# A change to a kernel

A Trainium2 kernel in raw Bass. Each change is traced through the code before it is run; then its result is given, and at the end why.

## The inputs

From the reference program:

~~~python
D_MODEL = 1024
BATCH = 1
SEQ = 1024
DEPTH = 1
DEC_BATCH = 1
DEC_SEQ = 32
PAST_LEN = 2048
CHUNK = 64
D_MIX = D_MODEL
D_MLSTM = D_MIX // 2
N_MLSTM_HEADS = 4
DH = D_MLSTM // N_MLSTM_HEADS
D_POOL = D_MIX - D_MLSTM
POOL_WINDOWS = (2, 4, 8, 16)
N_POOL_GROUPS = len(POOL_WINDOWS)
D_POOL_GROUP = D_POOL // N_POOL_GROUPS
POOL_STATE = max(POOL_WINDOWS) - 1
D_IN = 4 * D_MLSTM + 2 * N_MLSTM_HEADS + D_POOL
N_EXPERT_GROUPS = 4
EXPERTS_PER_GROUP = 4
N_EXPERTS = N_EXPERT_GROUPS * EXPERTS_PER_GROUP
TOP_K_INNER = 2
D_EXPERT = 512
EPS = 1e-6
M_INIT = -1e30
kernel_name = "hymba_mlstm_multipool_hiermoe_stream_step"
_drawn_inputs = setup_inputs
def setup_inputs(seed: int = 0) -> dict:
    key = jax.random.key(seed)
    ks = jax.random.split(key, 24)
    f32 = jnp.float32
    H = N_MLSTM_HEADS
    def nrm(k, shape, scale):
        return jax.random.normal(k, shape, f32) * scale
    b_gates = jnp.concatenate([nrm(ks[8], (DEPTH, H), 0.1),
                               jnp.linspace(3.0, 6.0, H, dtype=f32)[None, :] + nrm(ks[9], (DEPTH, H), 0.1)], axis=-1)
    return {
        'x_prompt': nrm(ks[0], (BATCH, SEQ, D_MODEL), 1.0),
        'x_sample': nrm(ks[1], (DEC_BATCH, DEC_SEQ, D_MODEL), 1.0),
        'state_mlstm_C': nrm(ks[2], (DEPTH, DEC_BATCH, H, DH, DH), 0.05),
        'state_mlstm_n': nrm(ks[3], (DEPTH, DEC_BATCH, H, DH), 0.05),
        'state_mlstm_m': nrm(ks[4], (DEPTH, DEC_BATCH, H), 1.0),
        'cache_pool': nrm(ks[5], (DEPTH, DEC_BATCH, POOL_STATE, D_POOL), 1.0),
        'norm1_g': 1.0 + nrm(ks[6], (DEPTH, D_MODEL), 0.02),
        'w_in': nrm(ks[7], (DEPTH, D_MODEL, D_IN), D_MODEL ** -0.5),
        'b_gates': b_gates,
        'mh_norm_g': 1.0 + nrm(ks[10], (DEPTH, D_MLSTM), 0.02),
        'pool_w': nrm(ks[11], (DEPTH, N_POOL_GROUPS, D_POOL_GROUP, D_POOL_GROUP), D_POOL_GROUP ** -0.5),
        'pool_scale': 1.0 + nrm(ks[12], (DEPTH, D_POOL), 0.1),
        'w_out': nrm(ks[13], (DEPTH, D_MIX, D_MODEL), D_MIX ** -0.5),
        'norm2_g': 1.0 + nrm(ks[14], (DEPTH, D_MODEL), 0.02),
        'w_router_group': nrm(ks[15], (DEPTH, D_MODEL, N_EXPERT_GROUPS), D_MODEL ** -0.5),
        'b_router_group': nrm(ks[16], (DEPTH, N_EXPERT_GROUPS), 0.01),
        'w_router_expert': nrm(ks[17], (DEPTH, D_MODEL, N_EXPERTS), D_MODEL ** -0.5),
        'b_router_expert': nrm(ks[18], (DEPTH, N_EXPERTS), 0.01),
        'w_gate': nrm(ks[19], (DEPTH, N_EXPERTS, D_MODEL, D_EXPERT), D_MODEL ** -0.5),
        'w_up': nrm(ks[20], (DEPTH, N_EXPERTS, D_MODEL, D_EXPERT), D_MODEL ** -0.5),
        'w_down': nrm(ks[21], (DEPTH, N_EXPERTS, D_EXPERT, D_MODEL), D_EXPERT ** -0.5),
        'norm_f_g': 1.0 + nrm(ks[22], (D_MODEL,), 0.02),
    }
def setup_inputs(seed=0):
    import zlib
    import numpy as np
    out = dict(_drawn_inputs(seed))
    spreads = {}
    factors = {'mh_norm_g': 3.517,
     'b_router_group': 5.02,
     'b_router_expert': 25.015,
     'norm_f_g': 8.017,
     'norm2_g': 3.296}
    for name, (base, spread) in spreads.items():
        noise = np.random.default_rng([zlib.crc32(name.encode()), seed]).standard_normal(out[name].shape)
        drawn = base * np.exp(spread * noise) if base else spread * noise
        out[name] = jnp.asarray(drawn.astype(out[name].dtype))
    for name, factor in factors.items():
        out[name] = (out[name] * factor).astype(out[name].dtype)
    return out
~~~

## The kernel

This version passes the check below. Parts that the changes do not touch are left out, as marked.

~~~python
import concourse.bass as bass
from concourse import mybir
from contextlib import ExitStack
def hymba_step(nc, x_prompt, x_sample, state_C, state_n, state_m, cache_pool, norm1_g, w_in, b_gates,
               mh_norm_g, pool_w, pool_scale, w_out, norm2_g, w_rg, b_rg, w_re, b_re,
               w_gate, w_up, w_down, norm_f_g,
               y_prompt, y_sample, C_prompt, n_prompt, m_prompt, pool_prompt,
               C_sample, n_sample, m_sample, pool_sample):
    F32, I32, U32 = mybir.dt.float32, mybir.dt.int32, mybir.dt.uint32
    ALU, ACT, AX = mybir.AluOpType, mybir.ActivationFunctionType, mybir.AxisListType
    P = 128
    D = x_prompt.shape[2]
# ... lines 13 to 18 left out
    NE, FE = w_gate.shape[1], w_gate.shape[3]
    EG = w_rg.shape[2]
    EPG = NE // EG
    EPS = 1e-6
    M_INIT = -1e30
    KD = D // P
    KF = FE // P
    NT = SEQ // P + 1
    LAST = NT - 1
    DECP = 1
    TILE = [0, NT - 1] + list(range(1, NT - 1))
    ROWS = [DEC if t == DECP else P for t in range(NT)]
    START = [TILE[t] * P for t in range(NT)]
# ... lines 32 to 35 left out
    NP, RP, NQ = 5, 30, 4
    BLOCK = NP * RP
# ... lines 38 to 47 left out
    NR = EG + NE
# ... lines 49 to 51 left out
    ids_d = nc.dram_tensor("ids_d", [TABLE, 2], F32).ap()
# ... lines 53 to 57 left out
    with ctx:
        def sb(name, shape, dt=F32):
            return ctx.enter_context(nc.sbuf_tensor(name, shape, dt))
# ... lines 61 to 68 left out
        xbuf = sb("xbuf", [P, 4, D])
# ... lines 70 to 96 left out
        iof = sb("iof", [P, 64])
# ... lines 98 to 109 left out
        brt = sb("brt", [P, NR])
# ... lines 111 to 115 left out
        sm = sb("sm", [P, 96])
# ... lines 117 to 129 left out
        rt = sb("rt", [P, 160])
        oh = sb("oh", [P, NT, 3, NE])
        cnt = sb("cnt", [P, NE])
        slotf = sb("slotf", [P, 2, NT])
        fs = sb("fs", [P, 5, NT + 2])
# ... lines 135 to 140 stand in the diff
        place_of = sb("place_of", [P, NP, RP])
        NEAR = 4096.0
        szv = sb("szv", [P, NE])
        tab = sA[0:1, :, :].rearrange("p h t -> p (h t)")[:, 0:(NB + 1 - NE) * NE].rearrange("p (j e) -> p j e", e=NE)
        cube = dexp[:, :, :].rearrange("p h t -> p (h t)").rearrange("p (a e f) -> p a e f", a=2, e=NE)
# ... lines 146 to 151 left out
        off = 2 * KD * FE + KF * D
# ... lines 153 to 171 left out
        assert off + KD * NP * 32 <= 15 * D
        PICKED = (LAST - 1, LAST)
        xp = [win[:, (15 + i) * D:(16 + i) * D].rearrange("p (k f) -> p k f", k=KD) for i in range(2)]
        xg1 = win[:, 17 * D:17 * D + NP * PIECE].rearrange("p (a d) -> p a d", a=NP)
        pick = [win[:, 19 * D + i * BLOCK:19 * D + (i + 1) * BLOCK].rearrange("p (a i) -> p a i", a=NP) for i in range(2)]
        PICKB = ((2, 0, 3), (3, 3, 6), (0, 6, 8))
        yb = [win[:, t * D:(t + 1) * D] for t in range(NT)]
        fb = [win[:, (15 + i) * D:(16 + i) * D] for i in range(2)]
        fy = [win[:, (17 + i) * D:(18 + i) * D] for i in range(2)]
        scrap = win[:, 19 * D:20 * D]
# ... lines 182 to 206 left out
        S = {n: sem(n) for n in names}
# ... lines 208 to 216 left out
        xp_ready, pick_ready, picked = sem("xp_ready"), sem("pick_ready"), sem("picked")
# ... lines 218 to 244 left out
        def h2_bank(t, n):
            return (turn_a(t), turn_b(t))[n] if t == LAST - 1 else n
# ... lines 247 to 249 left out
        def after(eng, name, count):
            eng.wait_ge(S[name], count)
# ... lines 252 to 254 left out
        def _(sp):
            def load_x(t):
                src = x_prompt[0, START[t]:START[t] + P, :] if t != DECP else x_sample[0, :, :]
                sp.dma_start(xbuf[0:ROWS[t], t % 4, :], src).then_inc(x_in[t % 4], 16)
# ... lines 259 to 265 left out
            def small(dst, src):
                sp.dma_start(dst, src, allow_slow_non_contiguous=True).then_inc(S["small_in"], 16)
# ... lines 268 to 274 left out
            def late(dst, src):
                sp.dma_start(dst, src, allow_slow_non_contiguous=True).then_inc(S["late_in"], 16)
# ... lines 277 to 287 left out
            for rows in (h2_d, z_d):
                sp.dma_start(rows[TOK, :].rearrange("(p n) -> p n", p=P), wr[:, 0, NR:NR + D // P]).then_inc(S["ids_zeroed"], 16)
            load_x(3)
            def load_gate_up(e, half):
                for n, (dst, src) in enumerate(((wg, w_gate), (wu, w_up))):
                    sp.dma_start(dst[:, half * KH:(half + 1) * KH, :],
                                 src[0, bass.ds(e, 1), :, :].rearrange(
# ... lines 295 to 301 left out
            def spread_a(t):
# ... lines 303 to 307 left out
                sp.dma_start(dexp[0:R, :, 0:R], ab_d[t % 2, :, 0:R].unsqueeze(0).broadcast_to([R, H, R])
                             ).then_inc(S["ab_in"], 16)
            spread_a(0)
            for t in range(NT):
# ... lines 312 to 320 left out
                after(sp, "x1_ready", 2 * (t + 1))
                for q in range(NQ):
                    sp.dma_start(z_d[START[t]:START[t] + R, q * PIECE:(q + 1) * PIECE].rearrange("p (m i) -> p m i", m=KD),
                                 xbuf[0:R, t % 4, :].rearrange("p (m q i) -> p m q i", m=KD, q=NQ)[:, :, q, :]
                                 ).then_inc(S["x1_stored"], 16)
                after(sp, "xn2_ready", t + 1)
                if t == PICKED[0]:
                    after(sp, "h2_filled", 16)
# ... lines 329 to 335 stand in the diff
            after(sp, "out_done", NT)
            for half in range(2):
# ... lines 338 to 354 left out
            sp.dma_start(nfg, norm_f_g.rearrange("(a d) -> a d", a=1).broadcast_to([P, D])).then_inc(nf_in, 16)
# ... lines 356 to 360 left out
        def _(pool):
            step = [0]
            def link(ins):
                step[0] += 1
                ins.then_inc(S["pool_step"], 1)
                pool.wait_ge(S["pool_step"], step[0])
# ... lines 367 to 371 left out
            link(g.memset(empty[:, :, 0], float(NQ * TOK)))
# ... lines 373 to 403 left out
            def pool_mean(t):
# ... lines 405 to 426 left out
                g.tensor_tensor(dlt[:, :, 0:R], dlt[:, :, 0:R], cur[:, :, HIST:HIST + R],
                                ALU.subtract).then_inc(S["dlt_ready"], 1)
# ... lines 429 to 449 left out
            def load_ids(row):
                src = ids_d[bass.ds(row, 32 * NP), :].rearrange("(i a) n -> i (a n)", a=NP)
# ... lines 452 to 548 left out
            pieces = ids_d[bass.ds(last, BLOCK), :].rearrange("(i a) n -> a i n", a=NP)
            for a in range(NP):
                i, at = (0, a * RP) if a < NP - 1 else (1, 0)
                pool.dma_start(fid[at:at + RP, i, :], pieces[a]).then_inc(fid_in, 16)
# ... lines 553 to 567 left out
            for i, n in enumerate(FROWS):
                g.indirect_dma_start(out=fb[i][0:n, :], out_offset=None, in_=z_d, in_offset=bass.IndirectOffsetOnAxis(
                    ap=frow[0:n, i, 0:1].bitcast(U32), axis=0)).then_inc(base_in, 16)
# ... lines 571 to 592 left out
        def _(act):
            step = [0]
            def link(ins):
                step[0] += 1
                ins.then_inc(S["act_step"], 1)
                act.wait_ge(S["act_step"], step[0])
            a = nc.scalar
            def rsqrt_start(src, rows, c, n, scale, done):
                link(a.activation(sm[0:rows, c:c + n], src, ACT.Ln, bias=epst[0:rows, :], scale=scale))
                a.activation(sm[0:rows, c + n:c + 2 * n], sm[0:rows, c:c + n], ACT.Exp, scale=-0.5).then_inc(S[done], 1)
# ... lines 603 to 609 left out
            def v_out(t):
# ... lines 611 to 617 left out
                a.activation(vaug[0:R, b, :, 0:DH], bank(turn_a(t), R, H, DH), ACT.Copy).then_inc(S["v_ready"], 1)
# ... lines 619 to 637 left out
            def route_exps(t):
# ... lines 639 to 641 left out
                a.activation(rt[0:R, 30:31], rt[0:R, 29:30], ACT.Exp).then_inc(S["rexp"], 1)
# ... lines 643 to 650 left out
            def u_pair():
                after(act, "u_done", 2)
                for t in (0, DECP):
                    R, b = ROWS[t], t % 2
                    a.activation(ubuf[:, b, 0:3, HIST:HIST + R], pair_of(2, t, 0), ACT.Copy)
                    a.activation(ubuf[:, b, 3:4, HIST:HIST + R], pair_of(2, t, 1), ACT.Copy).then_inc(S["u_ready"], 1)
            def q_k(t):
                R, b = ROWS[t], t % 2
                after(act, "q_done", t + 1)
                a.activation(qT[:, b, :, 0:R], bank(turn_a(t), P, H, R), ACT.Copy).then_inc(S["q_ready"], 1)
                after(act, "k_done", t + 1)
                a.activation(kT[:, b, :, 0:R], bank(turn_b(t), P, H, R), ACT.Copy, scale=DH ** -0.5).then_inc(S["k_ready"], 1)
            def gates_u(t):
                R, b = ROWS[t], t % 2
                after(act, "gz_ready", t + 1)
                a.activation(sm[0:R, 60:64], sm[0:R, 56:60], ACT.Exp, scale=-1.0).then_inc(S["gexp"], 1)
                after(act, "gu1", t + 1)
                a.activation(sm[0:R, 68:72], sm[0:R, 64:68], ACT.Ln).then_inc(S["gln"], 1)
# ... lines 669 to 675 left out
                a.activation(ubuf[:, b, :, HIST:HIST + R], bank(turn_a(t), P, NG, R), ACT.Copy).then_inc(S["u_ready"], 1)
            def head_norm(t):
                R = ROWS[t]
                after(act, "hv_ready", t + 1)
                for h in range(H):
                    link(a.activation(nsb[0:R, h, 0:DH], isb[0:R, h, 0:DH], ACT.Square, accum_out=sm[0:R, 16 + h:17 + h]))
                rsqrt_start(sm[0:R, 16:20], R, 20, H, 1.0 / DH, "hs0")
# ... lines 683 to 690 left out
            def mix_a(t):
                R = ROWS[t]
                after(act, "hmt2_done", t + 1)
                a.activation(mixT[:, 0:H, 0:R], bank(4, P, H, R), ACT.Copy).then_inc(S["mixa_ready"], 1)
            def norm_2(t):
                R = ROWS[t]
                after(act, "x1_ready", 2 * t + 2)
                after(act, "xn2_ready", t)
# ... lines 699 to 707 stand in the diff
            norm_in(0)
            after(act, "consts", 1)
# ... lines 710 to 719 stand in the diff
                if i < NT:
                    if i != 2:
# ... lines 722 to 744 left out
            for n in range(2):
                last = a.activation(uout[:, n, :], B[4 + n][0:HIST, :], ACT.Copy)
            last.then_inc(S["ul_out"], 1)
            after(act, "nT_done", 1)
            a.activation(gt[:, :, :], B[6][0:H, 0:2 * P].rearrange("p (a b) -> p a b", a=2), ACT.Copy
# ... lines 750 to 756 left out
            for n, no in enumerate((n_prompt, n_sample)):
# ... lines 758 to 782 left out
            for n, group in enumerate(GROUPS):
# ... lines 784 to 790 left out
                if n == 1:
                    act.wait_ge(base_in, 16 * 2)
                    for i, rows in enumerate(FROWS):
                        a.activation(natural(fy[i], rows), quarters(fb[i], rows), ACT.Copy).then_inc(base_ready, 1)
            act.wait_ge(norm_ready, 1)
            for t in SHARED:
                a.activation(natural(yb[t], ROWS[t]), quarters(xa[t], ROWS[t]), ACT.Copy, scale=fs[0:ROWS[t], 3, t:t + 1]
                             ).then_inc(scaled, 1)
            for at, i in enumerate((1, 0)):
# ... lines 800 to 802 left out
            link(a.activation(fs[:, 1, NT:NT + 2], fs[:, 0, NT:NT + 2], ACT.Ln, bias=epst[:, :], scale=1.0 / D))
            a.activation(fs[:, 2, NT:NT + 2], fs[:, 1, NT:NT + 2], ACT.Exp, scale=-0.5).then_inc(fs1, 1)
        @block.vector
        def _(dve):
            step = [0]
            def link(ins):
                step[0] += 1
                ins.then_inc(S["dve_step"], 1)
                dve.wait_ge(S["dve_step"], step[0])
            v = nc.vector
            def wide(x, shape):
                return x.unsqueeze(2).broadcast_to(shape)
            def newton(rows, ss, y0, c, n, scale):
                t1, t2 = sm[0:rows, c:c + n], sm[0:rows, c + n:c + 2 * n]
                link(v.tensor_scalar(t1, ss, scale, EPS, ALU.mult, ALU.add))
                link(v.tensor_tensor(t2, y0, y0, ALU.mult))
                link(v.tensor_tensor(t2, t2, t1, ALU.mult))
                link(v.tensor_scalar(t2, t2, -0.5, 1.5, ALU.mult, ALU.add))
                link(v.tensor_tensor(t1, t2, y0, ALU.mult))
                return t1
            def norm_x(t):
                R = ROWS[t]
                after(dve, "rs0", t + 1)
                r = newton(R, sm[0:R, 0:1], sm[0:R, 2:3], 3, 1, 1.0 / D)
                after(dve, "xT_done", t)
                v.tensor_scalar(xn[0:R, :], xbuf[0:R, t % 4, :], r, None, ALU.mult).then_inc(S["xn_ready"], 1)
            def h_evac(t):
# ... lines 830 to 834 left out
                for n in range(2):
                    last = v.tensor_tensor(hT[:, 4 * n:4 * n + 4, c:c + R], bank(n, P, 4, R),
                                           wide(g1[:, 4 * n:4 * n + 4], [P, 4, R]), ALU.mult)
# ... lines 838 to 846 stand in the diff
            def sigmoid_o(t):
                R, b = ROWS[t], t % 2
# ... lines 849 to 862 left out
            def mix_start(t):
# ... lines 864 to 868 left out
                v.tensor_copy(dcy[:, :], B[0][:, 0:H]).then_inc(S["dcy_ready"], 1)
                after(dve, "kt_done", t + 1)
# ... lines 871 to 876 stand in the diff
            def partial_logits(t):
                R = ROWS[t]
                after(dve, "lo_done", t + 1)
                v.tensor_copy(lgT[:, 0:R], B[7][:, 0:R]).then_inc(S["lgT_ready"], 1)
            def logits(t):
                R = ROWS[t]
                after(dve, "lg_done", t + 1)
# ... lines 884 to 930 stand in the diff
                dve.wait_ge(xt_raw, NP)
                v.tensor_tensor(xgS.rearrange("p k a i -> p k (a i)"), xgS.rearrange("p k a i -> p k (a i)"),
                                wide(g2m[:, :], [P, KD, NP * 32]), ALU.mult).then_inc(base_scaled, 1)
            def first_rows():
                dve.wait_ge(base_scaled, 1)
                after(dve, "out_done", NT)
                for n, (b, k0, k1) in enumerate(PICKB):
                    dve.wait_ge(picked, n + 1)
                    for k in range(k0, k1):
                        at = B[b][:, (k - k0) * BLOCK:(k - k0 + 1) * BLOCK].rearrange("p (a i) -> p a i", a=NP)
                        v.scalar_tensor_tensor(out=xgT[:, k, :, 0:RP], in0=at, scalar=g2m[:, k:k + 1], in1=xgS[:, k, :, 0:RP],
                                               op0=ALU.mult, op1=ALU.add).then_inc(gx_ready, 1)
# ... lines 943 to 954 stand in the diff
                v.tensor_copy(slots[0:R, :, t:t + 1], slotf[0:R, :, t:t + 1]).then_inc(S["slot_ready"], 1)
            def numerators(t):
# ... lines 957 to 961 left out
                link(v.tensor_tensor(isb[0:R, 0:3, :], bank(4, R, 3, V1), wide(inter[:, 0:3], [R, 3, V1]), ALU.mult))
# ... lines 963 to 968 stand in the diff
                    last = v.scalar_tensor_tensor(out=st[:, h, :], in0=st[:, h, :], scalar=dcy[:, h:h + 1], in1=src,
                                                  op0=ALU.mult, op1=ALU.add)
                last.then_inc(S["state_ready"], 1)
            def gate_logs(t):
                R = ROWS[t]
                gz, az, e, u, lnu = (sm[0:R, c:c + n] for c, n in ((48, 8), (56, 4), (60, 4), (64, 4), (68, 4)))
                nd, ru = sm[0:R, 72:76], sm[0:R, 76:80]
# ... lines 976 to 982 left out
                link(v.scalar_tensor_tensor(out=nd, in0=u, scalar=1.0, in1=e, op0=ALU.subtract, op1=ALU.subtract))
# ... lines 984 to 986 left out
                link(v.tensor_tensor(nd, lnu, nd, ALU.subtract))
                v.scalar_tensor_tensor(out=glg[0:R, H:2 * H], in0=z, scalar=0.0, in1=nd, op0=ALU.min,
                                       op1=ALU.subtract).then_inc(S["gl_ready"], 1)
            def gate_read(t):
                R = ROWS[t]
                after(dve, "eo_ready", t + 1)
                if t == DECP:
                    v.tensor_tensor(sm[0:R, 48:56], B[turn_b(t)][3 * R:4 * R, DM // H - 3 * 2:DM // H + 2],
# ... lines 995 to 997 left out
                v.tensor_tensor(sm[0:R, 48:56], B[turn_g(t)][0:R, DM - OG:OG], bgt[0:R, :], ALU.add).then_inc(S["g_read"], 1)
                dve.wait_ge(S["g_read"], t + 1)
            def head_out(t):
                R, b = ROWS[t], t % 2
                den = sm[0:R, 88:92]
                dve.wait_ge(S["nsb_ready"], t + 1)
                raw = nsb[0:R, :, DH:V1]
                link(v.scalar_tensor_tensor(out=den.unsqueeze(2), in0=raw, scalar=-1.0, in1=raw, op0=ALU.mult, op1=ALU.max))
                link(v.tensor_tensor(den, den, hmt[0:R, 64:64 + H], ALU.max))
                link(v.reciprocal(den, den))
# ... lines 1008 to 1013 stand in the diff
                v.tensor_tensor(isb[0:R, :, 0:DH], isb[0:R, :, 0:DH], sig[0:R, b, :].rearrange("p (h d) -> p h d", h=H),
                                ALU.mult).then_inc(S["hm_ready"], 1)
            def scans(t):
# ... lines 1017 to 1026 left out
                link(v.tensor_tensor(A4[:, 0:R], bcs[:, 0:R], mrun[:, b, 0:R], ALU.subtract))
                link(v.tensor_copy(m_after(t), mrun[:, b, R - 1:R]))
                after(dve, "hmT_done", t)
                v.tensor_tensor(HM[0:H, 0:R], gi, bcs[:, 0:R], ALU.subtract).then_inc(S["scan_ready"], 1)
# ... lines 1031 to 1033 left out
            def mix_b(t):
# ... lines 1035 to 1037 left out
                v.tensor_tensor(mixT[:, H:H + NG, 0:R], bank(0, P, NG, R), wide(psc[:, :], [P, NG, R]),
                                ALU.mult).then_inc(S["mixb_ready"], 1)
            def residual(t):
                R = ROWS[t]
                for n, name in enumerate(("out0_done", "out_done")):
                    b = out_bank(t, n)
                    if t == DECP:
                        after(dve, "out_done", t + 1)
                        for h in range(H):
                            at = xbuf[0:R, t % 4, 512 * n + DH * h:512 * n + DH * h + DH]
                            last = v.tensor_tensor(at, B[b][R * h:R * h + R, DH * n:DH * n + DH], at, ALU.add)
                        last.then_inc(S["x1_ready"], 1)
                        continue
                    after(dve, name, t + 1)
# ... lines 1052 to 1060 stand in the diff
            v.memset(cnt[:, :], 0.0)
            v.memset(oh[:, DECP], 0.0)
# ... lines 1063 to 1068 left out
            link(v.tensor_copy(iof[:, :], ioi[:, :]))
            link(v.tensor_scalar(ecap[:, :], iof[:, 0:NE], float(CAP), None, ALU.mult))
            for a in range(NP):
                v.tensor_scalar(place_of[:, a, :], iof[:, 0:RP], float(NP), a - NEAR, ALU.mult, ALU.add)
            p0 = 0
            for r, count in SLOTS + ((RP, NE - NS),):
# ... lines 1075 to 1100 stand in the diff
                    h_evac(DECP)
                if i == 1:
# ... lines 1103 to 1111 left out
                if 2 <= i:
                    partial_logits(i - 2)
                    logits(i - 2)
                if 1 <= i <= NT:
# ... lines 1116 to 1121 stand in the diff
                if 1 <= i <= NT:
                    mix_b(i - 1)
# ... lines 1124 to 1138 left out
                    scans(i)
                if 3 < i + 1 < NT:
# ... lines 1141 to 1148 stand in the diff
            def across(x):
                return x.unsqueeze(1).broadcast_to([P, NE, NE])
            link(v.scalar_tensor_tensor(out=key, in0=cnt[:, :], scalar=float(NE), in1=iof[:, 0:NE], op0=ALU.mult, op1=ALU.add))
            for e in range(2):
                link(v.memset(key[:, e:e + 1], e - 2.0))
            link(v.tensor_tensor(cube[:, 0], across(key), wide(key, [P, NE, NE]), ALU.is_lt))
            link(v.tensor_reduce(out=pos, in_=cube[:, 0], axis=AX.X, op=ALU.add))
            link(v.tensor_tensor(cube[:, 0], across(iof[:, 0:NE]), wide(pos, [P, NE, NE]), ALU.is_equal))
            link(v.tensor_tensor(cube[:, 1], cube[:, 0], across(szv[:, :]), ALU.mult))
            link(v.tensor_reduce(out=size, in_=cube[:, 1], axis=AX.X, op=ALU.add))
            link(v.tensor_scalar(rt[:, 0:MAXB], iof[:, 0:MAXB], float(BLOCK), None, ALU.mult))
            link(v.tensor_tensor(over, cnt[:, :], size, ALU.subtract))
            link(v.tensor_tensor(big, wide(over, [P, NE, MAXB]), rt[:, 0:MAXB].unsqueeze(1).broadcast_to([P, NE, MAXB]), ALU.is_gt))
            link(v.tensor_reduce(out=ext, in_=big, axis=AX.X, op=ALU.add))
            link(v.tensor_tensor_scan(xin, ones[:, 0:NE], ext, 0.0, ALU.mult, ALU.add))
            link(v.tensor_tensor(xpos, xin, ext, ALU.subtract))
            ej, bj, rj = (tabf[:, c * NJ:(c + 1) * NJ] for c in range(3))
            ex, bx, jx = ej[:, NE:NJ], bj[:, NE:NJ], iof[0:1, 0:NJ - NE]
            row = [1, NJ - NE, NE]
            def all_j(x):
                return x[0:1].unsqueeze(1).broadcast_to(row)
            link(v.tensor_tensor(cube[0:1, 1], cube[0:1, 0], wide(iof[0:1, 0:NE], [1, NE, NE]), ALU.mult))
            link(v.tensor_reduce(out=ej[:, 0:NE], in_=cube[0:1, 1].rearrange("p e f -> p f e"), axis=AX.X, op=ALU.add))
            link(v.tensor_tensor(tab[:, :, :], all_j(xin), wide(jx, row), ALU.is_le))
            link(v.tensor_reduce(out=ex, in_=tab[:, :, :], axis=AX.X, op=ALU.add))
            link(v.tensor_scalar(ex, ex, float(NE - 1), None, ALU.min))
            link(v.scalar_tensor_tensor(out=val, in0=xpos, scalar=float(-BLOCK), in1=size, op0=ALU.mult, op1=ALU.add))
            link(v.tensor_tensor(tab[:, :, :], all_j(iof[:, 0:NE]), wide(ex, row), ALU.is_equal))
            link(v.tensor_tensor(tab[:, :, :], tab[:, :, :], all_j(val), ALU.mult))
            link(v.memset(bj[:, 0:NE], 0.0))
            link(v.tensor_reduce(out=bx, in_=tab[:, :, :], axis=AX.X, op=ALU.add))
            link(v.scalar_tensor_tensor(out=bx, in0=jx, scalar=float(BLOCK), in1=bx, op0=ALU.mult, op1=ALU.add))
            link(v.scalar_tensor_tensor(out=rj, in0=ej, scalar=float(CAP), in1=bj, op0=ALU.mult, op1=ALU.add))
            link(v.tensor_scalar(rj, rj, float(NE * CAP), None, ALU.min))
            link(v.tensor_copy(tabi[:, 0:NJ], ej))
            link(v.tensor_copy(tabi[:, NJ:2 * NJ], rj))
            link(v.tensor_scalar(rt[0:1, 0:1], xin[0:1, NE - 1:NE], float(NE), None, ALU.add))
            link(v.tensor_scalar(rt[0:1, 1:2], rt[0:1, 0:1], -3.0, None, ALU.add))
            v.tensor_copy(tabi[:, 2 * NJ:2 * NJ + 2], rt[0:1, 0:2]).then_inc(S["table_ready"], 1)
# ... lines 1188 to 1192 left out
            def gather_scale(j):
                dve.wait_ge(xt_raw, j + NP)
                dve.wait_ge(gu_done, 4 * j + 4)
                v.tensor_tensor(xgT.rearrange("p k a i -> p k (a i)"), xgS.rearrange("p k a i -> p k (a i)"),
                                wide(g2m[:, :], [P, KD, NP * 32]), ALU.mult).then_inc(gx_ready, 1)
# ... lines 1198 to 1207 left out
            def results(j, r, n_added):
                if n_added is not None:
                    dve.wait_ge(added, 16 * NP * n_added)
                for n, (b, m0, m1) in enumerate(YB):
                    dve.wait_ge(dn_done, 3 * j + (n + 1))
                    v.transpose(yrow[:, :, 32 * m0:32 * m1].rearrange("p a (m i) -> p m a i", i=32),
                                y_window(b, m1 - m0, r)).then_inc(y_ready, 1)
            def gate_rows(j):
                dve.wait_ge(y_ready, 3 * j + 3)
                dve.wait_ge(rolled, j + 2)
                v.tensor_tensor(yrow, yrow, ents[3][:, :, 1:2].broadcast_to([P, NP, PIECE]), ALU.mult).then_inc(y_gated, 1)
# ... lines 1219 to 1287 left out
        def _(pe):
            def mm(out, lhsT, rhs, first=True, last=True):
                return nc.tensor.matmul(out, lhsT, rhs, start=first, stop=last)
            def transposed(b, src, rows, name, n=4, sems=S):
                for k in range(n):
                    ins = nc.tensor.transpose(bank(b, P, n, rows)[:, k], src[:, k * P:(k + 1) * P], ident[0:rows, 0:rows])
                if name:
                    ins.then_inc(S[name], 1)
            def x_transposes(t):
# ... lines 1297 to 1305 left out
                if t > 2:
                    after(pe, "state_ready", t - 1)
# ... lines 1308 to 1321 stand in the diff
                for h in range(H):
                    last = mm(B[b][R * h:R * h + R, 0:w], hT_of(t, k), win_v[:, k, c + h * w:c + h * w + w],
# ... lines 1324 to 1480 left out
            def router_sums(t):
                R = ROWS[t]
                after(pe, "lgT_ready", t + 1)
                mm(B[7][0:R, P:P + NR], lgT[:, 0:R], stk[:, :]).then_inc(S["lg_done"], 1)
            def ranks(t):
# ... lines 1486 to 1489 left out
                mm(B[7][:, NE:2 * NE], ones[0:R, :], oh[0:R, t, 2, :]).then_inc(S["rank_done"], 1)
            def first_picks(t):
                i = t - PICKED[0]
                pe.wait_ge(xp_ready, i + 1)
                pe.wait_ge(pick_ready, i + 1)
# ... lines 1495 to 1500 left out
            def state_transposes():
                after(pe, "ul_ready", 2)
                after(pe, "mixa_ready", NT)
                after(pe, "nsb_ready", NT)
                for n in range(2):
                    for c in range(NG):
                        last = nc.tensor.transpose(B[4 + n][0:HIST, c * GW:(c + 1) * GW], ulast[:, n, c, :], ident[:, :])
                last.then_inc(S["ulT_done"], 1)
                after(pe, "state_ready", NT)
                for n, st in enumerate((Cp, Cs)):
                    last = nc.tensor.transpose(B[6][0:H, n * P:(n + 1) * P], st[:, :, DH], ident[:, :])
                last.then_inc(S["nT_done"], 1)
            after(pe, "ident_ready", 1)
            x_transposes(0)
            for i in range(NT + 2):
# ... lines 1516 to 1580 left out
                if i == 0:
# ... lines 1582 to 1584 left out
                        last = nc.tensor.transpose(bank(3, P, NG, HIST)[:, n], cach[:, n * GW:(n + 1) * GW],
                                                   ident[0:HIST, 0:HIST])
# ... lines 1587 to 1596 stand in the diff
                if 1 <= i <= NT:
                    pool_mix(i - 1)
# ... lines 1599 to 1612 left out
                if 1 <= i <= NT:
                    out_of_pool(i - 1, i)
                    if i == 2:
                        after(pe, "hT_ready", 4)
                        after(pe, "k_ready", 3)
                        after(pe, "x1_ready", 1)
# ... lines 1619 to 1631 left out
            def gate_up(j, r):
                N = NP * r
                pe.wait_ge(gx_ready, KD + j - 1)
                for half in range(2):
                    for f in range(KF):
                        for n, w in enumerate((wg, wu)):
# ... lines 1638 to 1691 left out
def kernel(**inputs):
# ... lines 1693 to 1702 left out
    one, seq, d = inputs["x_prompt"].shape
# ... lines 1704 to 1713 left out
~~~

## The check

Each version is built for the chip and then run in the instruction-level simulator with its race detector on. The run must end, and the outputs must be finite and agree with the reference within bounds. A version can fail by a data race, a semaphore race, a deadlock, NaN or inf, wrong values, a read of memory that it has not written, or a refusal by the build. The simulator fills memory that was never written with NaN and refuses most reads of bytes that still belong to an earlier tile.

## Change 1, to the kernel above

~~~diff
--- before.py
+++ after.py
@@ -135,6 +135,11 @@
         idraw = sb("idraw", [P, NP, 2])[:, :, :]
         idt = sb("idt", [P, NP], I32)[:, :]
         slots = sb("slots", [P, 2, NT], I32)
+        below = sb("below", [P, EPG, EPG])
+        seat = sb("seat", [P, 2, EPG])
+        duel = sb("duel", [P, (EG + 1) * EPG * EPG])[:, :].rearrange("p (g a b) -> p g a b", g=EG + 1, a=EPG)
+        wins = sb("wins", [P, 3, (EG + 1) * EPG])
+        kept = sb("kept", [P, NE])
         RS = sorted(set(r for r, _ in SLOTS))
         qf = sb("qf", [P, 1])
         past = sb("past", [P, len(RS), 2])
@@ -329,7 +334,7 @@
                 sp.dma_start(h2_d[START[t]:START[t] + R, :], xn2[0:R, :]).then_inc(S["h2_stored"], 16)
                 if t + 4 < NT:
                     after(sp, "x1_stored", 16 * NQ * (t + 1))
-                    after(sp, "h2T_done", t + 1)
+                    after(sp, "h2T_done", 2 * (t + 1))
                     load_x(t + 4)
             after(sp, "h2_stored", 16 * NT)
             after(sp, "lo_done", NT)
@@ -699,9 +704,9 @@
                 after(act, "h2_stored", 16 * t)
                 link(a.activation(xn2[0:R, :], xbuf[0:R, t % 4, :], ACT.Square, accum_out=sm[0:R, 8:9]))
                 rsqrt_start(sm[0:R, 8:9], R, 9, 1, 1.0 / D, "rs20")
-                if t in PICKED:
-                    a.activation(xp[t - PICKED[0]], xbuf[:, t % 4, :].rearrange("p (f k) -> p k f", k=KD), ACT.Copy
-                                 ).then_inc(xp_ready, 1)
+            def picked_rows(t):
+                a.activation(xp[t - PICKED[0]], xbuf[:, t % 4, :].rearrange("p (f k) -> p k f", k=KD), ACT.Copy
+                             ).then_inc(xp_ready, 1)
             act.dma_start(g1[:, :], norm1_g[0, :].rearrange("(k p) -> p k", p=P), allow_slow_non_contiguous=True).then_inc(S["g1_in"], 16)
             act.preload_act_table_set("natural_log_exp_and_others")
             after(act, "dve_step", 1)
@@ -710,10 +715,12 @@
             for i in range(NT + 2):
                 if i == NT:
                     decay_matrix(LAST)
+                    picked_rows(LAST - 1)
                     head_norm(LAST)
                     mix_a(LAST)
                     route_exps(LAST - 1)
                     norm_2(LAST)
+                    picked_rows(LAST)
                     continue
                 if i + 1 < NT and i != 1:
                     norm_in(i + 1)
@@ -838,9 +845,9 @@
                 last.then_inc(S["hT_ready"], 1)
             def h2_evac(t):
                 R = ROWS[t]
-                after(dve, "h2T_done", t + 1)
                 after(dve, "lo_done", t)
                 for n in range(2):
+                    after(dve, "h2T_done", 2 * t + n + 1)
                     last = v.tensor_tensor(h2T[:, 4 * n:4 * n + 4, 0:R], bank(h2_bank(t, n), P, 4, R),
                                            wide(g2[:, 4 * n:4 * n + 4], [P, 4, R]), ALU.mult)
                 last.then_inc(S["h2T_ready"], 1)
@@ -871,6 +878,10 @@
                 dve.wait_ge(S["hmt_ready"], t + 1)
                 v.tensor_tensor(kw[0:R, :, :], bank(6, R, H, DH), wide(hmt[0:R, 96:96 + H], [R, H, DH]),
                                 ALU.mult).then_inc(S["kw_ready"], 1)
+                if t < LAST:
+                    decayed(t)
+            def decayed(t):
+                R = ROWS[t]
                 after(dve, "st_done", t + 1)
                 after(dve, "d_ready", t + 1)
                 v.tensor_tensor(dexp[0:R, :, 0:R], bank(5, R, H, R), dexp[0:R, :, 0:R], ALU.mult).then_inc(S["p_ready"], 1)
@@ -884,47 +895,57 @@
                 v.scalar_tensor_tensor(out=rt[0:R, 0:NR], in0=B[7][0:R, P:P + NR], scalar=sm[0:R, 11:12], in1=brt[0:R, :],
                                        op0=ALU.mult, op1=ALU.add).then_inc(S["lo_read"], 1)
                 dve.wait_ge(S["lo_read"], t + 1)
-            def first_max(R, src, mx, onehot, tmp):
-                link(v.tensor_reduce(out=mx, in_=src, axis=AX.X, op=ALU.max))
-                link(v.tensor_tensor(tmp, src, mx.broadcast_to([R, 4]), ALU.is_equal))
-                link(v.scalar_tensor_tensor(out=tmp, in0=tmp, scalar=-8.0, in1=iof[0:R, 0:4], op0=ALU.mult, op1=ALU.add))
-                link(v.tensor_reduce(out=rt[0:R, 159:160], in_=tmp, axis=AX.X, op=ALU.min))
-                link(v.tensor_tensor(onehot, tmp, rt[0:R, 159:160].broadcast_to([R, 4]), ALU.is_equal))
             def routing(t):
                 R = ROWS[t]
-                r = rt[0:R]
-                lg, lgs = rt[0:R, 0:EG], rt[0:R, 20:24]
-                goh, oh1, oh2, tmp = rt[0:R, 32:36], rt[0:R, 36:40], rt[0:R, 40:44], rt[0:R, 44:48]
-                les, les2 = rt[0:R, 48:52], rt[0:R, 52:56]
-                mg, m1, m2 = rt[0:R, 56:57], rt[0:R, 57:58], rt[0:R, 58:59]
-                cube = rt[0:R, 64:64 + NE]
-                first_max(R, lg, mg, goh, tmp)
-                link(v.tensor_tensor(lgs, lg, mg.broadcast_to([R, EG]), ALU.subtract))
-                link(v.tensor_tensor(cube.rearrange("p (e g) -> p e g", e=EPG),
-                                     rt[0:R, EG:NR].rearrange("p (g e) -> p e g", e=EPG),
-                                     goh.unsqueeze(1).broadcast_to([R, EPG, EG]), ALU.mult))
-                link(v.tensor_reduce(out=les, in_=cube.rearrange("p (e g) -> p e g", e=EPG), axis=AX.X, op=ALU.add))
-                first_max(R, les, m1, oh1, tmp)
-                link(v.scalar_tensor_tensor(out=les2, in0=oh1, scalar=M_INIT, in1=les, op0=ALU.mult, op1=ALU.add))
-                first_max(R, les2, m2, oh2, tmp)
-                v.tensor_tensor(rt[0:R, 29:30], m2, m1, ALU.subtract).then_inc(S["rexp_in"], 1)
-                for n, o in enumerate((oh1, oh2)):
-                    link(v.tensor_tensor(oh[0:R, t, n, :].rearrange("p (g e) -> p g e", e=EPG),
-                                         wide(goh, [R, EG, EPG]), o.unsqueeze(1).broadcast_to([R, EG, EPG]), ALU.mult))
-                v.tensor_tensor(oh[0:R, t, 2, :], oh[0:R, t, 0, :], oh[0:R, t, 1, :], ALU.add).then_inc(S["route_ready"], 1)
+                five = rt[0:R, 0:NR].rearrange("p (g e) -> p g e", e=EPG)
+                cubed = [R, EG + 1, EPG, EPG]
+                ge = duel[0:R]
+                ahead, lost, rank = (wins[0:R, c, :].rearrange("p (g e) -> p g e", e=EPG) for c in range(3))
+                goh = rt[0:R, 32:36]
+                link(v.tensor_tensor(ge, five.unsqueeze(3).broadcast_to(cubed), five.unsqueeze(2).broadcast_to(cubed), ALU.is_ge))
+                link(v.tensor_tensor(ge, ge, below[0:R].unsqueeze(1).broadcast_to(cubed), ALU.mult))
+                link(v.tensor_reduce(out=ahead, in_=ge, axis=AX.X, op=ALU.add))
+                link(v.tensor_reduce(out=lost, in_=ge.rearrange("p g a b -> p g b a"), axis=AX.X, op=ALU.add))
+                link(v.tensor_tensor(rank, lost, ahead, ALU.subtract))
+                link(v.tensor_tensor(goh, rank[:, 0], seat[0:R, 0], ALU.is_equal))
+                two = cube_of(R)
+                link(v.tensor_tensor(two, rank[:, 1:], seat[0:R, 1].unsqueeze(1).broadcast_to([R, EG, EPG]), ALU.is_le))
+                v.tensor_tensor(oh[0:R, t, 2, :].rearrange("p (g e) -> p g e", e=EPG), two, wide(goh, [R, EG, EPG]), ALU.mult
+                                ).then_inc(S["route_ready"], 1)
+                dve.wait_ge(S["route_ready"], t + 1)
+            def cube_of(R):
+                return rt[0:R, 64:64 + NE].rearrange("p (g e) -> p g e", e=EPG)
+            def picks_of(t):
+                R = ROWS[t]
+                one = cube_of(R)
+                rank = wins[0:R, 2, :].rearrange("p (g e) -> p g e", e=EPG)
+                link(v.tensor_tensor(one, rank[:, 1:], seat[0:R, 0].unsqueeze(1).broadcast_to([R, EG, EPG]), ALU.is_equal))
+                link(v.tensor_tensor(oh[0:R, t, 0, :].rearrange("p (g e) -> p g e", e=EPG), one, wide(rt[0:R, 32:36], [R, EG, EPG]),
+                                     ALU.mult))
+                link(v.tensor_tensor(oh[0:R, t, 1, :], oh[0:R, t, 2, :], oh[0:R, t, 0, :], ALU.subtract))
+            def gaps(t):
+                R = ROWS[t]
+                diff = rt[0:R, 64:64 + NE]
+                link(v.tensor_reduce(out=rt[0:R, 56:57], in_=rt[0:R, 0:EG], axis=AX.X, op=ALU.max))
+                v.tensor_tensor(rt[0:R, 20:24], rt[0:R, 0:EG], rt[0:R, 56:57].broadcast_to([R, EG]), ALU.subtract)
+                link(v.tensor_tensor(diff, oh[0:R, t, 1, :], oh[0:R, t, 0, :], ALU.subtract))
+                link(v.tensor_tensor(diff, diff, rt[0:R, EG:NR], ALU.mult))
+                v.tensor_reduce(out=rt[0:R, 29:30], in_=diff, axis=AX.X, op=ALU.add).then_inc(S["rexp_in"], 1)
+            def shares(t):
+                R = ROWS[t]
                 after(dve, "rexp", t + 1)
                 link(v.scalar_tensor_tensor(out=rt[0:R, 60:61], in0=rt[0:R, 30:31], scalar=1.0, in1=rt[0:R, 28:29],
                                             op0=ALU.add, op1=ALU.mult))
                 link(v.reciprocal(ent[0:R, 0, t, 1:2], rt[0:R, 60:61]))
                 link(v.tensor_tensor(ent[0:R, 1, t, 1:2], ent[0:R, 0, t, 1:2], rt[0:R, 30:31], ALU.mult))
             def first_picks(t):
-                i, place = t - PICKED[0], rt[:, 80:81]
+                i, place = t - PICKED[0], (kept if t == LAST - 1 else rt[:, 80:96])[:, 0:1]
                 link(v.scalar_tensor_tensor(out=rt[:, 128 + i:129 + i], in0=oh[:, t, 2, 0:1], scalar=-NEAR, in1=place,
                                             op0=ALU.mult, op1=ALU.add))
                 v.tensor_scalar(pick[i], place_of[:, :, :], rt[:, 128 + i:129 + i], sm[:, 11:12], ALU.is_equal, ALU.mult
                                 ).then_inc(pick_ready, 1)
-            def first_turn():
-                for c in range(NP):
+            def first_turn(pieces):
+                for c in pieces:
                     dve.wait_ge(first[c], 16)
                     v.transpose(xgS[:, :, c, :], xg1[:, c, :].rearrange("p (i k) -> p k i", k=KD)).then_inc(xt_raw, 1)
             def first_scale():
@@ -943,12 +964,18 @@
             def places(t):
                 R = ROWS[t]
                 after(dve, "rank_done", t + 1)
-                place = rt[0:R, 80:96]
+                place = kept[0:R] if t == LAST - 1 else rt[0:R, 80:96]
                 link(v.tensor_tensor(place, B[7][0:R, 0:NE], cnt[0:R, :], ALU.add))
                 link(v.tensor_tensor(place, place, ecap[0:R, :], ALU.add))
                 v.tensor_tensor(cnt[:, :], B[7][:, NE:2 * NE], cnt[:, :], ALU.add).then_inc(S["rank_read"], 1)
                 if t in PICKED:
                     first_picks(t)
+                else:
+                    seats(t)
+            def seats(t):
+                R, place = ROWS[t], rt[0:ROWS[t], 80:96]
+                if t == LAST - 1:
+                    place = kept[0:R]
                 for n in range(2):
                     link(v.tensor_tensor(rt[0:R, 96 + 16 * n:112 + 16 * n], oh[0:R, t, n, :], place, ALU.mult))
                     link(v.tensor_reduce(out=slotf[0:R, n, t:t + 1], in_=rt[0:R, 96 + 16 * n:112 + 16 * n], axis=AX.X, op=ALU.add))
@@ -963,6 +990,9 @@
                 link(v.tensor_tensor(isb[0:R, 3:4, :], h3[:, 0:1], wide(inter[:, 3:4], [R, 1, V1]), ALU.mult))
                 v.tensor_tensor(nsb[0:R, 0:3, :], bank(5, R, 3, V1), isb[0:R, 0:3, :], ALU.add)
                 v.tensor_tensor(nsb[0:R, 3:4, :], h3[:, 1:2], isb[0:R, 3:4, :], ALU.add).then_inc(S["nsb_ready"], 1)
+                if t < LAST:
+                    new_state(t)
+            def new_state(t):
                 st = Cs if t == DECP else Cp
                 for h in range(H):
                     src = B[6][:, 2 * V1:3 * V1] if h == 3 else bank(1, P, 3, V1)[:, h]
@@ -1008,6 +1038,10 @@
                 v.tensor_tensor(isb[0:R, :, 0:DH], nsb[0:R, :, 0:DH], wide(den, [R, H, DH]), ALU.mult).then_inc(S["hv_ready"], 1)
                 if t == 1:
                     h_evac(3)
+                if t == LAST:
+                    new_state(LAST)
+                    partial_logits(LAST - 1)
+                    first_turn(range(2, 4))
                 after(dve, "hs0", t + 1)
                 r = newton(R, sm[0:R, 16:20], sm[0:R, 24:28], 28, H, 1.0 / DH)
                 link(v.tensor_tensor(isb[0:R, :, 0:DH], isb[0:R, :, 0:DH], wide(r, [R, H, DH]), ALU.mult))
@@ -1052,9 +1086,14 @@
                     v.tensor_tensor(xbuf[0:R, t % 4, 512 * n:512 * n + 512], B[b][0:R, :],
                                     xbuf[0:R, t % 4, 512 * n:512 * n + 512], ALU.add).then_inc(S["x1_ready"], 1)
             def norm_x1(t):
+                rms_x1(t)
+                scale_x1(t)
+            def rms_x1(t):
                 R = ROWS[t]
                 after(dve, "rs20", t + 1)
-                r = newton(R, sm[0:R, 8:9], sm[0:R, 10:11], 11, 1, 1.0 / D)
+                newton(R, sm[0:R, 8:9], sm[0:R, 10:11], 11, 1, 1.0 / D)
+            def scale_x1(t):
+                R, r = ROWS[t], sm[0:ROWS[t], 11:12]
                 after(dve, "h2_stored", 16 * t)
                 v.tensor_scalar(xn2[0:R, :], xbuf[0:R, t % 4, :], r, None, ALU.mult).then_inc(S["xn2_ready"], 1)
             link(v.memset(epst[:, :], EPS))
@@ -1075,26 +1114,47 @@
                 n = NP * r
                 v.memset(szv[:, p0:p0 + count], float(n))
                 p0 += count
+            link(v.tensor_tensor(below[:, :, :], iof[:, 0:EPG].unsqueeze(2).broadcast_to([P, EPG, EPG]),
+                                 iof[:, 0:EPG].unsqueeze(1).broadcast_to([P, EPG, EPG]), ALU.is_lt))
+            for n, c in enumerate((EPG - 1, EPG - 2)):
+                link(v.tensor_scalar(seat[:, n, :], iof[:, 0:EPG], float(-c), None, ALU.add))
             for n in range(NG):
                 link(v.tensor_scalar(inv0[:, n, :], iof[:, 1:17], float(2 << n), None, ALU.min))
             link(v.reciprocal(inv0[:, :, :], inv0[:, :, :]))
             for i in range(NT + 2):
                 if i == NT:
                     mix_start(LAST)
+                    norm_x1(LAST - 1)
+                    decayed(LAST)
                     mix_b(LAST)
                     h2_evac(LAST - 1)
-                    first_turn()
+                    first_turn(range(0, 2))
                     numerators(LAST)
-                    partial_logits(LAST - 1)
                     head_out(LAST)
                     logits(LAST - 1)
                     routing(LAST - 1)
+                    picks_of(LAST - 1)
+                    gaps(LAST - 1)
+                    first_turn(range(4, NP))
                     first_scale()
+                    shares(LAST - 1)
                     residual(LAST)
                     places(LAST - 1)
                     h2_evac(LAST)
-                    norm_x1(LAST)
-                    continue
+                    dve.wait_ge(pick_ready, 1)
+                    rms_x1(LAST)
+                    partial_logits(LAST)
+                    logits(LAST)
+                    routing(LAST)
+                    picks_of(LAST)
+                    seats(LAST - 1)
+                    places(LAST)
+                    gaps(LAST)
+                    scale_x1(LAST)
+                    first_rows()
+                    shares(LAST)
+                    seats(LAST)
+                    break
                 if i + 1 < NT and i != 1:
                     norm_x(i + 1)
                 if i + 1 == DECP:
@@ -1116,6 +1176,9 @@
                     mix_start(i - 1)
                 if 2 <= i:
                     routing(i - 2)
+                    picks_of(i - 2)
+                    gaps(i - 2)
+                    shares(i - 2)
                     places(i - 2)
                 if i < NT and i != 1:
                     sigmoid_o(i)
@@ -1141,8 +1204,8 @@
                     h_evac(i + 1)
                 if 1 <= i <= NT:
                     residual(i - 1)
-                    norm_x1(i - 1)
-            first_rows()
+                    if i - 1 < LAST - 1:
+                        norm_x1(i - 1)
             NJ = NB + 1
             dve.wait_ge(S["rank_read"], NT)
             key, pos, size, base, over, ext, xin, xpos, thr, row1, row2, val = (vec[:, c, :] for c in range(12))
@@ -1308,14 +1371,13 @@
                 transposed(1, xn[0:R, 512:1024], R, "xT_done")
             def h2_transposes(t):
                 R = ROWS[t]
-                after(pe, "x1_ready", 2 * t + 2)
+                after(pe, "x1_ready", 2 * t + (1 if t == LAST else 2))
                 after(pe, "hT_ready", min(t + 3, NT))
-                if t == LAST - 1:
-                    after(pe, "x1_ready", 2 * t + 2)
-                else:
+                if t != LAST - 1:
                     after(pe, "mixb_ready", t + 1)
                     after(pe, "state_ready", t + 1)
-                transposed(h2_bank(t, 0), xbuf[0:R, t % 4, 0:512], R, None)
+                transposed(h2_bank(t, 0), xbuf[0:R, t % 4, 0:512], R, "h2T_done")
+                after(pe, "x1_ready", 2 * t + 2)
                 transposed(h2_bank(t, 1), xbuf[0:R, t % 4, 512:1024], R, "h2T_done")
             def four_by(b, t, k, c, w):
                 R = ROWS[t]
@@ -1587,10 +1649,10 @@
                     last.then_inc(S["hist_done"], 1)
                 if i == NT + 1:
                     first_picks(LAST - 1)
-                    state_transposes()
                 if 2 <= i:
                     ranks(i - 2)
                 if i == NT + 1:
+                    state_transposes()
                     first_picks(LAST)
                 if i == 1:
                     after(pe, "late_in", 16 * LATE)
~~~

### Trace

1. Hunks in order.
 - Tiles: new SBUF `below`, `seat`, `duel`, `wins`, `kept` (64+32+320+240+64 = 720 bytes per partition).
 - SP: the `h2T_done` wait doubles to `2 * (t + 1)`.
 - ACT: the `xp` copy becomes `picked_rows`; 7 runs after `decay_matrix(LAST)`, 8 after `norm_2(LAST)`.
 - `h2_evac`: one wait per half.
 - `mix_start` is split off `decayed`.
 - Routing becomes pairwise comparison plus `picks_of`, `gaps`, `shares`.
 - `first_turn` takes pieces; `places` splits off `seats`; tile 7 uses `kept`.
 - `numerators` splits off `new_state`; for LAST it moves into `head_out`, with `partial_logits(7)` and two turns.
 - `norm_x1` splits into `rms_x1` and `scale_x1`.
 - DVE tail reordered, `continue` becomes `break`; `norm_x1(7)` moves to i = 9.
 - PE: `h2_transposes` increments per half; `ranks(8)` now precedes `state_transposes`.

2. Constants: NT = 9, LAST = 8, PICKED = (7, 8), DECP = 1. Tiles 7 and 8 use xbuf slots 3 and 0. The sum of SBUF is not printed, and growth is 720 bytes.

3. Does `h2T_done` still count right? PE increments once per half: tile t leaves 2t+1, then 2t+2. DVE waits `2 * t + n + 1`: 1 and 2 for t = 0, 9 and 10 for t = 4, 17 and 18 for t = 8. SP waits 2 at t = 0 before reloading slot 0. All printed users agree.

4. Is the routing arithmetic right? `below[a,b]` is a < b, so `ge` marks a earlier and not smaller. `ahead[a]` counts later entries beaten, `lost[b]` earlier ones that beat b. True rank r = lost + (3 − i) − ahead, so `rank` = r + i − 3. `seat[0]` = i − 3 selects r = 0, and `seat[1]` = i − 2 with `is_le` selects r ≤ 1. Ties go to the earlier index, as `first_max` did. `rank[:, 0]` is the group row, because `rt[0:NR]` is EG logits followed by group-major experts. `oh1 = oh2 − oh0`, and `gaps` sums (oh1 − oh0) × logits, which is m2 − m1. Values agree.

5. Are the operands legal and initialised? The shapes [R, 5, 4, 4] have three free dims, which fits the skill's ISA 4-D layout (SBUF page); each is an fp32 SBUF operand starting at partition 0, so no quadrant difference arises. `below` and `seat` are written from `iof` before the loop, linked. `duel`, `wins` and `cube_of` are written in `routing(t)` before their reads. `kept` is written for all 128 rows by `places(7)`.

6. Same-engine hazards in routing: the skill says DVE's DRAIN does not protect a read-after-write. Each step that feeds the next is inside `link`; the last product is followed by `dve.wait_ge(S["route_ready"], t + 1)`. The unlinked `rt[20:24]` write in `gaps` is followed by linked DVE operations before `rexp_in`, and DVE itself does not read it. ACT reads it only after that increment.

7. Can tile 8 overwrite tile 7's routing state? `picks_of(7)` and `gaps(7)` finish with `wins`, goh and the logits before `logits(8)`. `shares(7)` waits `rexp` 8 and consumes rt 28:31 before `gaps(8)`. The deferred `seats(7)` reads `oh[7]` and `kept`; `places(8)` uses rt 80:96. `gaps(8)` reuses rt 64:80 after `picks_of(8)` consumed it. After the loop `rt[:, 0:MAXB]` is rewritten, but `shares(8)` has already waited `rexp` 9. No overlap remains.

8. sm column 11: `first_picks(7)` reads r of tile 7 as a scalar, and `rms_x1(8)` rewrites it. Between them stands `dve.wait_ge(pick_ready, 1)`. For tile 8, `rms_x1(8)` is linked before `logits(8)` and `first_picks(8)`. ACT rewrites sm 8 only after `xn2_ready` 8, which `norm_x1(7)` gives.

9. Moved `norm_x1(7)`: it waits `rs20` 8 and `h2_stored` 112. ACT's `norm_2(7)` needs `x1_ready` 16 from `residual(7)` at i = 8, and SP iteration 6 supplies 112. `decayed(8)` then waits `d_ready` 9 from ACT, whose queue first passes `norm_2(7)`; nothing printed there waits on `norm_x1(7)`.

10. Does the tail deadlock? DVE: `new_state(8)` waits on nothing new, and `partial_logits(7)` needs `lo_done` 8, supplied through `h2_evac(7)` earlier. Five turns raise `xt_raw` 2, 4, 5 before `first_scale`. `gaps(7)` lets ACT pass `route_exps(7)` to `norm_2(8)`, which needs `x1_ready` 18, `xn2_ready` 8 and `h2_stored` 128, all upstream. `rms_x1(8)` gets `rs20` 9. `routing(8)` gives `route_ready` 9; PE performs `first_picks(7)` with counts 1 and 1, then `ranks(8)`. `places(8)` gives `pick_ready` 2, ACT gives `xp_ready` 2, and `first_picks(8)` feeds `first_rows`. `gaps(8)` precedes `first_rows`, so `rexp` 9 can arrive. `scale_x1(8)` frees SP at `xn2_ready` 9; nothing printed before it needs SP past that point. PE's hidden waits inside `first_picks` are not read. The printed chain has no cycle.

11. The `break` drops i = 10, which for DVE did logits, routing and places of tile 8; all now stand explicitly. Counts of `slot_ready` (9), `state_ready` (9) and `xn2_ready` (9) are whole.

12. `new_state(8)` delayed: it reads banks 1 and 6. `h2_transposes(8)` writes bank 1 only after `state_ready` 9, and `state_transposes` writes bank 6 after the same count. `nsb` is rewritten by ACT after `hv_ready`, and `new_state` does not touch it.

13. Early first half of `h2_transposes(8)`: `x1_ready` 17 means residual half 0 is written, so xbuf columns 0:512 are ready; half 1 waits 18. Bank 0 was read by `mix_b(8)`, closed by `mixb_ready` 9. Could the second residual read still be on bank 0? `out_bank` is left out, so this is undecided; nothing printed puts it there.

14. `picked_rows`: the reads follow `norm_2`'s `x1_ready` wait in the ACT queue, and slot 3 gets no later `load_x` because the last `load_x` is t = 8 into slot 0. For tile 7 the `win` destination is written later than before, and PE waits `xp_ready`.

15. Weighing: no printed line gives a fault. The riskiest new access is the bank 0 transpose after `x1_ready` 17; its printed guard is `mixb_ready` 9, with `out_bank` unseen. The rewrite of sm 11 is closed by the `pick_ready` wait. The version is expected to pass.

Verdict before the run: it passes the check (chance of passing: 77 in 100).

### Result

The version passed the check. It also gave the right result on a Trainium2 chip.

## Why change 1 passed

A near version failed with a data race:

~~~text
RaceCondition: Single-core race (core 0)
WRITE(sm) without proper synchronization with prior op READ(sm) which is DVE instruction #813, but this WRITE is only synchronized with DVE instructions through #812.
[cut]
~~~

From that version to this one:

~~~diff
--- before.py
+++ after.py
@@ -1142,4 +1142,5 @@
                     places(LAST - 1)
                     h2_evac(LAST)
+                    dve.wait_ge(pick_ready, 1)
                     rms_x1(LAST)
                     partial_logits(LAST)
~~~

The weak place is column 11 of `sm`. `first_picks(LAST - 1)` ends in a `tensor_scalar` that takes `sm[:, 11:12]` as its scalar, and that instruction is not inside `link`. `rms_x1(LAST)` calls `newton` with column 11, so its first linked operation overwrites the same column. This is a write after a read on one engine.

Before the change, `places` went straight on from `first_picks` to the slot loop, which has two linked operations in each of its two passes. Their waits covered the earlier read before `norm_x1(LAST)` wrote. The change moves that loop into `seats(LAST - 1)`, after `rms_x1(LAST)`, so those waits no longer stand between. Apart from the added `dve.wait_ge(pick_ready, 1)`, only `h2_evac(LAST)` and the wait that opens `rms_x1(LAST)` do. They wait on `h2T_done`, `lo_done` and `rs20`, and that `tensor_scalar` raises none of these.

The near version lacks just `dve.wait_ge(pick_ready, 1)`. Its message reports a write of `sm` against a read by #813, ordered only through #812. Likely #813 is the `tensor_scalar` and #812 the linked operation before it. The added wait is met by the increment on that very `tensor_scalar`, so the write follows the read.

The message supplies the deciding rule: queue order alone did not count as synchronization. The Trainium skill's vector engine page measures only the read-after-write case. Whether the near version goes wrong on a chip was not run.

The trace in hindsight. The forecast was right. Step 8 decided it: it pairs the read in `first_picks(7)` with the rewrite in `rms_x1(8)` and closes it with `dve.wait_ge(pick_ready, 1)`. The near version's race confirms that this wait is needed. The final weighing puts the bank 0 transpose first and this column second, although only the column has a failing run behind it. Step 13 leaves `out_bank` open; the pass reports no conflict there, without showing its body. Step 6 on what ACT reads after `rexp_in`, step 9 on the ACT queue before `norm_2(7)`, and step 10 on the waits inside `first_picks` and on who raises `lo_done` rest partly on left-out lines.

To carry over. When linked operations are moved later on the vector engine, list the unlinked reads that their waits had covered, and check that another wait stands before the next write to each operand, including a one-column scalar such as `sm[:, 11:12]`.
